# A change to a kernel

A Trainium2 kernel in raw Bass. Each change is traced through the code before it is run; then its result is given, and at the end why.

## The inputs

From the reference program:

~~~python
D_MODEL = 1024
BATCH = 1
SEQ = 256
DEPTH = 1
D_MIX = D_MODEL
D_MLSTM = D_MIX // 2
D_DIFF = D_MIX - D_MLSTM
ML_HEADS = 4
ML_HD = D_MLSTM // ML_HEADS
CONV_W = 4
CHUNK = 128
DA_HEADS = 4
DA_VD = D_DIFF // DA_HEADS
DA_QD = DA_VD // 2
Q_BLOCK = 128
REL_BUCKETS = 32
REL_MAX_DIST = 128
N_GROUPS = 4
EXP_PER_GROUP = 8
N_EXPERTS = N_GROUPS * EXP_PER_GROUP
TOP_K_FINE = 2
D_FF_EXP = 512
EPS = 1e-6
SUBLN_EPS = 1e-5
IN_COLS = 3 * D_MLSTM + 3 * D_DIFF
DEPTH_2 = 2
PLE_DIM = 256
D_FF = 2816
ROPE_THETA = 10000.0
RET_THETA = 10000.0
N_NORMS = 7
A_HEADS = 4
A_DK = 128
A_DV = 128
A_CHUNK = 64
B_Q_HEADS = 8
B_KV_HEADS = 2
B_HEAD_DIM = 64
B_WINDOW = 128
B_BLOCK = 128
C_HEADS = 4
C_DK = 256
C_DV = 512
C_CHUNK = 128
N_EVEN = (DEPTH_2 + 1) // 2
N_ODD = DEPTH_2 // 2
A_KW = A_HEADS * A_DK
A_VW = A_HEADS * A_DV
B_QW = B_Q_HEADS * B_HEAD_DIM
B_KW = B_KV_HEADS * B_HEAD_DIM
EVEN_IN = 2 * A_KW + 2 * A_VW + B_QW + 2 * B_KW
EVEN_OUT = A_VW + B_QW
C_KW = C_HEADS * C_DK
def setup_inputs(seed=0):
    out = dict(first_inputs(seed))
    for name, value in second_inputs(seed + 1).items():
        if name != "x":
            out[name + "_2"] = value
    return out
def setup_inputs(seed=0):
    import zlib
    import numpy as np
    out = dict(_drawn_inputs(seed))
    spreads = {}
    factors = {'b_rg': 3.401,
     'b_re': 3.521,
     'hgrn_lb_2': 6.872,
     'conv_b': 5.058,
     'm_norm_g': 3.312,
     'm_skip': 12.664,
     'da_norm_g': 2.976,
     'norm2_g': 2.815}
    for name, (base, spread) in spreads.items():
        noise = np.random.default_rng([zlib.crc32(name.encode()), seed]).standard_normal(out[name].shape)
        drawn = base * np.exp(spread * noise) if base else spread * noise
        out[name] = __import__('jax').numpy.asarray(drawn.astype(out[name].dtype))
    for name, factor in factors.items():
        out[name] = (out[name] * factor).astype(out[name].dtype)
    return out
~~~

## The kernel

This version passes the check below. Parts that the changes do not touch are left out, as marked.

~~~python
from contextlib import ExitStack
import numpy as np
import concourse.bass as bass
from concourse import mybir
ALU = mybir.AluOpType
ACT = mybir.ActivationFunctionType
F32 = mybir.dt.float32
F32R = mybir.dt.float32r
I32 = mybir.dt.int32
AX = mybir.AxisListType.X
P = 128
T = 256
NT = T // P
D = 1024
KC = D // P
UNIT = 2048
RING = 6
# ... lines 18 to 26 left out
EPS = 1e-6
# ... lines 28 to 41 left out
def _tables():
# ... lines 43 to 45 left out
    always = _table([
# ... lines 47 to 51 left out
        ("tie", np.concatenate([4 - np.arange(4), 8 - np.arange(8)])[None, :] * np.ones((P, 1))),
# ... lines 53 to 82 left out
ALWAYS_NAMES = ("ident", "fold", "mask3", "before", "slot", "tie")
def two_block_kernel(nc, a, out):
# ... lines 85 to 88 left out
    with ctx:
# ... lines 90 to 92 left out
        def sig(name):
            if name not in signals:
                signals[name] = ctx.enter_context(nc.semaphore(name))
            return signals[name]
        ring_at = (nc.sbuf_base + 31) // 32 * 32
        raw = sb("raw", [P, RING, UNIT])
        wl = nc.alloc_sbuf_tensor_at("wl", [P, RING, UNIT], F32R, offset=ring_at)
        wh = sb("wh", [P, RING, UNIT], F32R)
        ah = sb("ah", [P, 16, T], F32R)
        al = sb("al", [P, 16, T], F32R)
        x = sb("x", [P, NT, D])
        arena = sb("arena", [P, 12288])
# ... lines 105 to 107 left out
        gb = sb("gb", [P, D])
        vrow = gb[:, 0:256]
        vcol = sb("vcol", [P, 256])
        sm = sb("sm", [P, 176])
        nrounds_i = sb("nrounds_i", [1, 8], I32)
        acc = ctx.enter_context(nc.psum_tensor("acc", [P, 4, 512], F32))
        pw = ctx.enter_context(nc.psum_tensor("pw", [P, 4, 512], F32))
        def cst(name):
            c0, n = COLS[name]
            if name in ALWAYS_NAMES:
                return cA[:, c0:c0 + n]
            return cB[:, c0:c0 + n]
        ident = cst("ident")
# ... lines 121 to 155 left out
        silu_s = arena[:, 8192:8448]
        hid_s = arena[:, 8448:8704]
        zr = ctx.enter_context(nc.sbuf_tensor("zr", [P, P], F32R))
        sel = ctx.enter_context(nc.sbuf_tensor("sel", [P, NT, CAP], F32R))
        h2h = ah[:, 0:8, :].rearrange("p c t -> p (c t)").rearrange("p (t k f) -> p t k f", t=NT, k=KC)
        h2l = al[:, 0:8, :].rearrange("p c t -> p (c t)").rearrange("p (t k f) -> p t k f", t=NT, k=KC)
        xg = ah[:, 8:12, :].rearrange("p c t -> p (c t)").rearrange("p (k s) -> p k s", k=KC)
        hid = al[:, 8:10, :].rearrange("p c t -> p (c t)").rearrange("p (c s) -> p c s", c=4)
        sinks = sm[:, 160:168]
        qs, fk, ga = arena[:, 0:1024], arena[:, 1024:2048], arena[:, 2048:3072]
        qb, kb = arena[:, 3072:4096], arena[:, 4096:4352]
        ia = arena[:, 4352:5376].rearrange("p (t n) -> p t n", t=NT)
        vb = arena[:, 5376:5632].rearrange("p (t n) -> p t n", t=NT)
        qr, kr = arena[:, 5632:6656], arena[:, 6656:7168]
        kd, bsum, eb, ks = (arena[:, 7680 + 1024 * k:8704 + 1024 * k] for k in range(4))
        oh = bsum.rearrange("p (t h d) -> p t h d", t=NT, h=NH)
        swl = [scr[:, 384 * k:384 * (k + 1)] for k in range(2)]
        swt = [scr[:, 768 + 384 * k:768 + 384 * (k + 1)] for k in range(2)]
        vo = arena[:, 4096:8192].rearrange("p (t n) -> p t n", t=NT)
        go = arena[:, 8192:12288]
        oo = arena[:, 0:4096].rearrange("p (g d) -> p g d", g=8)
        ratt = [scr[:, 512 + 384 * k:896 + 384 * k] for k in range(2)]
# ... lines 178 to 183 stand in the diff
        pt = arena[:, 2048:2560].rearrange("p (t n) -> p t n", t=NT)
        def cols_unit(w, c0):
            return w[:, c0:c0 + 256].rearrange("(k p) n -> p k n", p=P)
        def rows_unit(w, k0):
            return w[k0 * P:(k0 + 2) * P, :].rearrange("(k p) n -> p k n", p=P)
        block = ctx.enter_context(nc.Block())
        UA = {"in": 0, "out": 12}
        NA = 16
        UB, n = {}, 0
        for l in range(2):
            for name, count in (("ffn1", 33), ("mix_in", 11 if l == 0 else 24), ("mix_out", 4 if l == 0 else 8),
                                ("ffn2", 33), ("ple_gate", 4), ("ple_proj", 1)):
                UB[(l, name)] = n
                n += count
        def norm_col(l, n, c):
            k = (l * 7 + n) * KC + c
            return vcol[:, k:k + 1]
        def small_col(k):
            return vcol[:, P + k:P + k + 1]
        V_CW, V_CB, V_MG, V_SK, V_DA, V_LB, V_HG, V_RG = 0, 16, 20, 24, 28, 29, 37, 38
        class Waits:
            def __init__(self, eng):
                self.eng, self.seen = eng, {}
            def more(self, name, n=1):
                self.seen[name] = self.seen.get(name, 0) + n
                self.eng.wait_ge(sig(name), self.seen[name])
# ... lines 210 to 212 left out
        def _(sp):
            w = Waits(sp)
            def load(ep, u, src, it=0, shape="p k n -> p (k n)"):
                sp.wait_ge(sig(f"{ep}_used"), it * RING + (u + 1))
                if not isinstance(it, int):
                    sp.wait_ge(sig("x_loaded"), 16)
                slot = u % RING
# ... lines 220 to 283 left out
        def _(pool):
# ... lines 285 to 287 left out
            def gain(vec, offset):
                small(gb[:, :], bass.AP(vec.tensor, offset, [[0, P], [1, D]]), "gain_loaded")
# ... lines 290 to 322 left out
            def onehots(i, nxt):
# ... lines 324 to 332 left out
                for t in range(NT):
                    pool.tensor_scalar(sel[:, t, :], cst("slot")[:, 0:CAP], now[:, t:t + 1], 1.0,
# ... lines 335 to 337 left out
                for t in range(NT):
                    pool.tensor_scalar(selg[:, t, :], cst("slot"), now[:, 2 + t:3 + t], now[:, 4 + t:5 + t],
# ... lines 340 to 350 left out
            for l in range(2):
                w.more("gain_free")
                gain(a["norm_g_2"], (l * 7 + 1) * D)
# ... lines 354 to 364 left out
                gain(a["norm_g_2"], (l * 7 + 3) * D)
# ... lines 366 to 371 left out
                gain(a["norm_g_2"], (l * 7 + 5) * D)
# ... lines 373 to 375 left out
                gain(a["norm_g_2"], (l * 7 + 6) * D)
# ... lines 377 to 390 left out
        def _(pe):
# ... lines 392 to 400 left out
            def features(ep, u, bank, lo=0, n=2, it=0, per=0):
                unit_ready(ep, u, it, per)
                s = u % RING
# ... lines 404 to 409 left out
            def tokens(ep, u, bank, c0=0, n=256, at=0):
                unit_ready(ep, u)
                s = u % RING
# ... lines 413 to 418 left out
            def rows(ep, u, chunk, start, stop, it=0, per=0):
                unit_ready(ep, u, it, per)
                s = u % RING
                for kk in range(2):
                    for t in range(NT):
                        for half in range(2):
                            c = kk * D + half * 512
# ... lines 426 to 439 left out
            pe.sem_inc(sig("a_used"), RING)
# ... lines 441 to 447 left out
            def project(u):
# ... lines 449 to 451 left out
                last.then_inc(sig("a_used"), 1)
# ... lines 453 to 456 left out
            mm(acc[0:NH, 3, 0:384], relb[0:33, :], cst("buckets")[0:33, :]).then_inc(sig("psum_for_dve"), 1)
            w.more("lam_prod")
            mm(acc[:, 1, 16:18], cst("mask3")[0:64, P:2 * P], sm[0:64, 88:90]).then_inc(sig("psum_for_act"), 1)
# ... lines 460 to 490 left out
            for h in range(NH):
                last = mm(acc[:, 2 + h // 2, (h % 2) * T:(h % 2 + 1) * T], cst(f"sel{h}")[0:NH, :], mx_row)
# ... lines 493 to 520 left out
            turn_heads(ob, acc[:, 0:2, :])
            for h in range(NH):
                for c in range(2):
                    b = pw[:, 2 * (h % 2) + c, :]
                    if h >= 2 and c == 0:
                        w.more("pairs_used")
                    q = pF[64 * c:64 * c + 64, F_Q + h * T:F_Q + (h + 1) * T]
                    k = pF[64 * c:64 * c + 64, F_K + h * T:F_K + (h + 1) * T]
                    mm(b[:, 0:P], q[:, 0:P], k[:, 0:P])
                    last = mm(b[:, P:P + T], q[:, P:T], k)
                last.then_inc(sig("pairs_ready"), 1)
                if h >= 2:
                    diff_out(w, mm, pe, h - 2)
            diff_out(w, mm, pe, NH - 2)
            diff_out(w, mm, pe, NH - 1)
            w.passed("pairs_used", 2)
            w.more("heads_copied", 2)
            w.more("act_ready", 4)
            rows("a", 12, 0, True, False)
            rows("a", 13, 2, False, False)
            turn_heads(ob2, pw[:, 0:2, :])
            w.more("act_ready", 4)
# ... lines 543 to 548 stand in the diff
            for t in range(NT):
                for c in range(KC):
                    last = mm(acc[:, 0, t * 36:(t + 1) * 36], h2T[:, c, t * P:(t + 1) * P], wr[:, c, :], c == 0, c == KC - 1)
            last.then_inc(sig("psum_for_dve"), 1)
            w.more("masks")
            ones = cst("mask3")[:, P:2 * P]
            mm(acc[:, 1, 0:32], cst("before"), masks[:, 0, :])
            mm(acc[:, 1, 32:64], cst("before"), masks[:, 1, :], True, False)
            mm(acc[:, 1, 32:64], ones, masks[:, 0, :], False, True)
            mm(acc[:, 1, 64:96], ones, masks[:, 0, :], True, False)
            mm(acc[:, 1, 64:96], ones, masks[:, 1, :], False, True).then_inc(sig("psum_for_dve"), 1)
            def zero(bank):
                return mm(bank.rearrange("p (a n) -> p a n", a=4), zr[:, :], zr[:, :].unsqueeze(1).broadcast_to([P, 4, P]), True, False)
            def gather(bank):
                for k in range(4 * bank, 4 * bank + 4):
                    for part, src in enumerate((h2h, h2l)):
                        c = (k % 4) * P + part * CAP
                        for t in range(NT):
                            last = mm(pw[:, bank, c:c + CAP], src[:, t, k, :], sel[:, t, :], t == 0, t == 1)
                last.then_inc(sig("gathered_low" if bank == 0 else "gathered"), 1)
            def scatter(t, half):
                for part in (ydh, ydl):
                    last = mm(acc[:, 2 * t + half, :], selT[:, t * P:(t + 1) * P], part[:, half * 512:(half + 1) * 512], False, False)
                return last
            w.more("h2_split", 2)
            w.more("sel_ready", 2)
            w.more("zr")
            gather(0)
            gather(1)
            w.more("positions_read")
            pe.wait_ge(sig("xg_ready"), 2)
            for b in range(4):
                zero(acc[:, b, :])
            for b in range(2):
                last = zero(pw[:, b, :])
# ... lines 584 to 590 stand in the diff
                pe.wait_ge(sig("xg_ready"), i * 2 + 2)
                for j in range(4):
                    if j == 2:
                        pe.wait_ge(sig("selT_ready"), i * 2 + 2)
                    unit_ready("m", j, i, 6)
                    for kk in range(4):
                        k = 4 * (j % 2) + kk
                        for part in (wh, wl):
                            last = mm(pw[:, 2 + j // 2, :], xg[:, k, :], part[:, j % RING, kk * 512:(kk + 1) * 512],
                                      k == 0 and part is wh, k == KC - 1 and part is wl)
                    last.then_inc(sig("m_used"), 1)
                pe.wait_ge(sig("sel_ready"), i * 2 + 4)
                pe.wait_ge(sig("yd_ready"), i + 1)
                gather(0)
                scatter(0, 0)
                scatter(0, 1)
                pe.wait_ge(sig("gus_ready"), i * 2 + 2)
                for gu in range(2):
                    for c in range(4):
                        last = mm(pw[:, 2, (gu * 4 + c) * CAP:(gu * 4 + c + 1) * CAP],
                                  gus[:, gu * 512 + c * P:gu * 512 + (c + 1) * P], cst("fold"))
                last.then_inc(sig("folded"), 1)
# ... lines 613 to 621 left out
                for j in range(4, 6):
                    unit_ready("m", j, i, 6)
                    for cc in range(2):
                        c = 2 * (j - 4) + cc
                        for half in range(2):
                            for part in (wh, wl):
                                last = mm(pw[:, half, :], hid[:, c, :],
                                          part[:, j % RING, cc * D + half * 512:cc * D + (half + 1) * 512],
                                          c == 0 and part is wh, c == 3 and part is wl)
                    last.then_inc(sig("m_used"), 1)
# ... lines 632 to 638 left out
            pe.wait_ge(sig("m_used"), total * 6 + RING)
            pe.sem_inc(sig("b_used"), RING)
# ... lines 641 to 681 left out
            def even():
# ... lines 683 to 697 left out
                for c in range(4):
                    mm(acc[:, c // 2, (c % 2) * T:(c % 2 + 1) * T], cst("rot"), qb[:, c * T:(c + 1) * T])
                for g in range(2):
                    mm(acc[:, 2, g * T:(g + 1) * T], cst(f"dup{g}"), kb)
                    last = mm(acc[:, 3, g * T:(g + 1) * T], cst(f"duprot{g}"), kb)
# ... lines 703 to 838 left out
        @block.scalar
        def _(act):
            w = Waits(act)
            def split(ep, u, it=0, per=0):
                act.wait_ge(sig(f"{ep}_landed{u % RING}"), 16 * ((per // RING) * it + (u // RING + 1)))
                act.activation(wh[:, u % RING, :], raw[:, u % RING, :], ACT.Copy).then_inc(sig(f"{ep}_hi"), 1)
            def used(ep, u, it=0, per=0):
                act.wait_ge(sig(f"{ep}_used"), per * it + (u + 1 + RING))
            def rms(scale=1.0, bias=0.0, src=None, n=2):
                w.more("meansq_ready")
                act.activation(sm[:, 12:12 + n], sm[:, 10:10 + n] if src is None else src, ACT.Sqrt,
                               scale=scale, bias=bias).then_inc(sig("rms_ready"), 1)
            def norm_in(col):
                rms()
                w.more("rstd_ready")
                act.activation(scr[:, D:2 * D], x[:, 1, :], ACT.Copy, scale=sm[:, 15:16]).then_inc(sig("xn_ready"), 1)
                highs(col, KC)
            def highs(col, n, chunk=0):
                for c in range(n):
                    if c % 2 == 0:
                        w.more("turned")
                    src = pw[:, c // 2, (c % 2) * T:(c % 2 + 1) * T]
# ... lines 861 to 866 stand in the diff
            w.more("psum_for_act")
            act.activation(vcol[:, :], acc[:, 2, 0:T], ACT.Copy).then_inc(sig("vcol"), 1)
            w.more("vcol")
            highs(lambda c: vcol[:, 112 + c:113 + c], KC)
            def evac_in(u):
                used("a", u)
                src = pw[:, u % 4, :]
                if u in (4, 5):
                    act.activation(pF[:, u * 512:(u + 1) * 512], src, ACT.Sigmoid).then_inc(sig("proj_evac"), 1)
                elif u < 10:
                    act.activation(pF[:, u * 512:(u + 1) * 512], src, ACT.Copy).then_inc(sig("proj_evac"), 1)
                else:
                    act.activation(vd[:, :, (u - 10) * 256:(u - 9) * 256], src.rearrange("p (t n) -> p t n", t=NT),
                                   ACT.Copy).then_inc(sig("proj_evac"), 1)
            for u in range(12):
                split("a", u)
                if u >= 2:
                    evac_in(u - 2)
                if u == 6:
                    w.more("psum_for_act")
                    act.activation(sm[:, 90:92], acc[:, 1, 16:18], ACT.Exp).then_inc(sig("act_result"), 1)
                    w.more("dve_result")
# ... lines 889 to 893 left out
            act.activation(scr[0:NH, 1024:1280], scr[0:NH, 1280:1536], ACT.Exp, scale=-1.0).then_inc(sig("gate_exp"), 1)
            w.more("gate_exp")
            act.activation(scr[0:NH, 1280:1536], scr[0:NH, 1024:1280], ACT.Ln, bias=1.0).then_inc(sig("act_result"), 1)
# ... lines 897 to 904 left out
            for h in range(NH):
                w.more("exponents_ready")
                e = scr[:, 768 + 384 * (h % 2):768 + 384 * (h % 2 + 1)]
                act.activation(e, e, ACT.Exp, scale=-1.0).then_inc(sig("exponentials"), 1)
# ... lines 909 to 912 left out
            act.activation(sm[:, 72:80], sm[:, 64:72], ACT.Sqrt).then_inc(sig("act_result"), 1)
# ... lines 914 to 917 left out
                w.more("weights_turned_psum")
                act.activation(dmixT, acc[:, 2, 0:384], ACT.Copy).then_inc(sig("weights_turned"), 1)
                w.more("heads_ready")
                act.activation(ob2[:, :, h, :], acc[:, 3, (h % 2) * T:(h % 2 + 1) * T].rearrange("p (t d) -> p t d", t=NT),
                               ACT.Copy).then_inc(sig("heads_copied"), 1)
            for h in range(NH):
                w.more("exponents_ready", 2)
                for c in range(2):
                    k = 96 + 4 * (h % 2) + c
                    lo = dlog[h % 2]
                    act.activation(lo[:, c, 0:P], lo[:, c, 0:P], ACT.Exp, bias=sm[:, k:k + 1],
                                   accum_out=sm[:, k + 8:k + 9]).then_inc(sig("exponentials"), 1)
                    act.activation(lo[:, c, P:P + T], lo[:, c, P:P + T], ACT.Exp, bias=sm[:, k + 2:k + 3],
                                   accum_out=sm[:, k + 10:k + 11]).then_inc(sig("exponentials"), 1)
                if h >= 1:
                    diff_copies(h - 1)
            diff_copies(NH - 1)
            w.more("dve_result")
            act.activation(sm[:, 72:80], sm[:, 64:72], ACT.Sqrt).then_inc(sig("act_result"), 1)
            w.more("heads_turned", 2)
            w.more("lam")
            for h in range(NH):
# ... lines 940 to 952 stand in the diff
            act.activation(rt[:, 82:84], rt[:, 82:84], ACT.Exp).then_inc(sig("act_result"), 1)
            act.wait_ge(sig("gathered_low"), 1)
            act.activation(xg[:, 0:4, :], pw[:, 0, :].rearrange("p (k s) -> p k s", k=4), ACT.Copy).then_inc(sig("xg_ready"), 1)
# ... lines 956 to 963 stand in the diff
                act.wait_ge(sig("m_used"), i * 6 + RING)
                act.wait_ge(sig("selT_ready"), i * 2 + 2)
                act.activation(ydh.rearrange("p (b n) -> p b n", b=2), pw[:, 0:2, :], ACT.Copy, scale=slot_gate).then_inc(sig("yd_high"), 1)
                split("m", 4, i, 6)
                act.wait_ge(sig("m_used"), i * 6 + (2 + RING))
                act.activation(gus[:, 0:512], pw[:, 2, :], ACT.Copy).then_inc(sig("gus_ready"), 1)
                split("m", 5, i, 6)
                act.wait_ge(sig("m_used"), i * 6 + (4 + RING))
                act.activation(gus[:, 512:1024], pw[:, 3, :], ACT.Copy).then_inc(sig("gus_ready"), 1)
                split("m", 6, i, 6)
                act.wait_ge(sig("gathered_low"), i + 2)
                act.activation(xg[:, 0:4, :], pw[:, 0, :].rearrange("p (k s) -> p k s", k=4), ACT.Copy).then_inc(sig("xg_ready"), 1)
                act.wait_ge(sig("folded"), i + 1)
                act.activation(silu_s, pw[:, 2, 0:256], ACT.Silu).then_inc(sig("silu"), 1)
                act.wait_ge(sig("hid_s"), i + 1)
                act.activation(hid[:, :, 0:CAP], hid_s.rearrange("p (c s) -> p c s", c=4), ACT.Copy).then_inc(sig("hid_high"), 1)
                split("m", 7, i, 6)
            total = nr * E + E
            act.wait_ge(sig("m_used"), total * 6 + RING)
            act.wait_ge(sig("selT_ready"), total * 2 + 2)
            act.activation(ydh.rearrange("p (b n) -> p b n", b=2), pw[:, 0:2, :], ACT.Copy, scale=slot_gate).then_inc(sig("yd_high"), 1)
            act.wait_ge(sig("m_hi"), total * 6 + 2)
            act.sem_inc(sig("b_hi"), 2)
# ... lines 987 to 994 stand in the diff
            def norm_in(col):
                sqrt_table()
                for t in range(NT):
                    w.more("x_new")
                    act.activation(junk[:, t, :], x[:, t, :], ACT.Square, accum_out=sm[:, 10 + t:11 + t]).then_inc(sig("act_step"), 1)
                    w.more("act_step")
                    act.activation(sm[:, 12 + t:13 + t], sm[:, 10 + t:11 + t], ACT.Sqrt, scale=1.0 / D,
                                   bias=eps_col(1.0)).then_inc(sig("rms_ready"), 1)
                highs(col, KC)
            def ffn(l, n, idx):
                u0, done = UB[(l, f"ffn{n}")], idx * FB
                norm_in(lambda c: norm_col(l, 4 * (n - 1), c))
                def activate(par, it, b):
                    act.wait_ge(sig("b_used"), it * 6 + (u0 + (3 * b + 1 if b else 2) + RING))
                    act.activation(scr[:, par * 512:(par + 1) * 512], pw[:, 2 * par, :], ACT.Silu).then_inc(sig("ff_silu"), 1)
                    act.wait_ge(sig("ff_hid"), it * 2 + (done + b + 1))
                    act.activation(ah[:, 8 + 2 * par:10 + 2 * par, :].rearrange("p c t -> p (c t)"),
                                   scr[:, 1024 + par * 512:1536 + par * 512], ACT.Copy).then_inc(sig("ff_high"), 1)
                silu_table()
                with act.Fori(0, 5) as it:
                    for par in range(2):
# ... lines 1016 to 1024 left out
            def residual_rms(u, factor):
                sqrt_table()
                if u is not None:
                    used("b", u)
                for t in range(NT):
# ... lines 1030 to 1036 left out
                    act.activation(junk[:, t, :].rearrange("p (b n) -> p b n", b=2), src,
                                   ACT.Square, accum_out=sm[:, 10 + t:11 + t]).then_inc(sig("squares"), 1)
                w.passed("gained", 2 if u is None else 1)
                w.more("squares", 2)
                act.activation(sm[:, 12:14], sm[:, 10:12], ACT.Sqrt, scale=factor / D, bias=eps_col(factor)).then_inc(sig("rms_ready"), 1)
            def eps_col(factor):
                return sm[:, 169:170] if factor == 4.0 else sm[:, 168:169]
            def trig(l):
# ... lines 1045 to 1047 left out
                act.activation(cos, trig_in[l], ACT.Sin, scale=0.5).then_inc(sig("act_result"), 1)
            def ple(l):
                w.passed("x_new", 2)
# ... lines 1051 to 1062 left out
            def even():
# ... lines 1064 to 1083 left out
                for j in range(3, 11):
# ... lines 1085 to 1089 left out
                    if j == 8:
# ... lines 1091 to 1093 left out
                        act.activation(ks, bsum, ACT.Exp, scale=-1.0).then_inc(sig("act_result"), 1)
# ... lines 1095 to 1101 left out
                for h in range(8):
                    k = 96 + 8 * (h % 2)
                    w.more("exponents_ready")
                    for t, (c0, n) in enumerate(((0, P), (P, T))):
                        e = swl[h % 2][:, c0:c0 + n]
                        act.activation(e, e, ACT.Exp, bias=sm[:, k + t:k + t + 1], accum_out=sm[:, k + 2 + t:k + 3 + t]).then_inc(sig("exponentials"), 1)
                    act.activation(sm[:, k + 4:k + 6], sm[:, k:k + 2], ACT.Exp, bias=sinks[:, h:h + 1]).then_inc(sig("exponentials"), 1)
# ... lines 1109 to 1120 left out
                act.activation(sm[:, 72:80], sm[:, 64:72], ACT.Sqrt).then_inc(sig("act_result"), 1)
# ... lines 1122 to 1126 left out
            def odd():
# ... lines 1128 to 1147 left out
                for h in range(NH):
                    w.more("heads_ready")
                    for t in range(NT):
                        g = t * 4 + h
                        act.activation(oo[:, g, :], pw[:, 2 + t, :], ACT.Copy).then_inc(sig("ro_saved"), 1)
                        act.activation(scr[:, 1536:2048], pw[:, 2 + t, :], ACT.Square, accum_out=sm[:, 136 + g:137 + g]).then_inc(sig("ro_copied"), 1)
                        w.more("ro_copied")
                    act.activation(sm[:, 144 + h:152:4], sm[:, 136 + h:144:4], ACT.Sqrt, scale=1.0 / 512,
                                   bias=eps_col(1.0)).then_inc(sig("act_result"), 1)
# ... lines 1157 to 1169 left out
        def _(dve):
            w = Waits(dve)
            def then(ins, name="dve_step", n=1):
                ins.then_inc(sig(name), 1)
                w.more(name, n)
            def split(ep, u, it=0, per=0):
                dve.wait_ge(sig(f"{ep}_hi"), per * it + (u + 1))
                dve.tensor_tensor(wl[:, u % RING, :], raw[:, u % RING, :], wh[:, u % RING, :].bitcast(F32),
                                  ALU.subtract).then_inc(sig(f"{ep}_lo"), 1)
            def mean_square(eps=EPS):
                for t in range(NT):
                    dve.tensor_tensor_reduce(scr[:, t * D:(t + 1) * D], x[:, t, :], x[:, t, :], 1.0 / D, eps,
                                             ALU.mult, ALU.add, sm[:, 10 + t:11 + t]).then_inc(sig("dve_step"), 1)
                w.more("dve_step", 2)
                dve.sem_inc(sig("meansq_ready"), 1)
            def norm_in(col):
                mean_square()
                w.more("rms_ready")
                then(dve.reciprocal(sm[:, 14:16], sm[:, 12:14]))
                dve.sem_inc(sig("rstd_ready"), 1)
                dve.tensor_scalar(scr[:, 0:D], x[:, 0, :], sm[:, 14:15], None, ALU.mult).then_inc(sig("xn_ready"), 1)
# ... lines 1191 to 1207 left out
            mean_square()
            w.more("rms_ready")
            then(dve.reciprocal(sm[:, 14:16], sm[:, 12:14]))
            dve.sem_inc(sig("rstd_ready"), 1)
            dve.tensor_scalar(scr[:, 0:D], x[:, 0, :], sm[:, 14:15], None, ALU.mult).then_inc(sig("xn_ready"), 1)
# ... lines 1213 to 1218 left out
            def convolution():
                w.more("proj_evac", 2)
                for s in range(4):
                    for c in range(4):
                        src, dst = pF[:, F_C + c * T:F_C + (c + 1) * T], cact[:, c * T:(c + 1) * T]
                        tap = small_col(V_CW + (3 - s) * 4 + c)
                        if s == 0:
                            ins = dve.tensor_scalar(dst, src, tap, small_col(V_CB + c), ALU.mult, ALU.add)
                        else:
                            ins = dve.scalar_tensor_tensor(dst[:, s:T], src[:, 0:T - s], tap, dst[:, s:T], ALU.mult, ALU.add)
# ... lines 1229 to 1231 left out
            def lam():
                w.more("act_result")
                then(dve.tensor_tensor(sm[:, 92:93], sm[:, 90:91], sm[:, 91:92], ALU.subtract))
                then(dve.tensor_scalar(sm[:, 92:93], sm[:, 92:93], LAM0, None, ALU.add))
                then(dve.tensor_scalar(sm[:, 93:94], small_col(V_DA), 1.0 - LAM0, None, ALU.mult))
                dve.sem_inc(sig("lam"), 1)
            def gate_rows():
# ... lines 1239 to 1242 left out
                then(dve.tensor_scalar(f, acc[0:NH, 0, T:2 * T], gbias[0:NH, 1:2], None, ALU.add), n=2)
                then(dve.tensor_scalar(g_abs, f, -1.0, None, ALU.mult))
                dve.tensor_tensor(g_abs, f, g_abs, ALU.max).then_inc(sig("dve_result"), 1)
                dve.tensor_scalar(g_i, acc[0:NH, 0, 0:T], gbias[0:NH, 0:1], None, ALU.add).then_inc(sig("dve_step"), 1)
# ... lines 1247 to 1250 left out
                then(dve.tensor_tensor_scan(fsum, ones_row, f, 0.0, ALU.mult, ALU.add))
                then(dve.tensor_tensor(a_row, g_i, fsum, ALU.subtract))
                then(dve.tensor_tensor_scan(mx_row, ones_row, a_row, 0.0, ALU.mult, ALU.max))
                then(dve.tensor_tensor(nm_row, fsum, mx_row, ALU.add))
# ... lines 1255 to 1285 left out
            for h in range(NH):
# ... lines 1287 to 1290 left out
                then(dve.tensor_tensor(e, e, cst("mask3"), ALU.mult))
# ... lines 1292 to 1313 left out
            def head_rstd(src, eps):
# ... lines 1315 to 1317 left out
                dve.tensor_scalar(sm[:, 64:72], sm[:, 64:72], 1.0 / P, eps, ALU.mult, ALU.add).then_inc(sig("dve_result"), 1)
# ... lines 1319 to 1323 left out
            for h in range(NH):
# ... lines 1325 to 1328 left out
                then(dve.scalar_tensor_tensor(y, src, small_col(V_MG + h), y, ALU.mult, ALU.add))
# ... lines 1330 to 1334 left out
            def diff_soft(h):
# ... lines 1336 to 1339 left out
                for t, (c0, n) in enumerate(((0, P), (P, T))):
                    bias = btile[:, h, T - n:T].unsqueeze(1).broadcast_to([P, 2, n])
                    dve.scalar_tensor_tensor(lo[:, :, c0:c0 + n], b[:, :, c0:c0 + n], 64 ** -0.5, bias, ALU.mult, ALU.add).then_inc(sig("dve_step"), 1)
# ... lines 1343 to 1354 left out
                then(dve.reciprocal(sm[:, 112:116], sm[:, k + 8:k + 12]))
                then(dve.tensor_scalar(sm[:, 113:116:2], sm[:, 113:116:2], sm[:, 92:93], None, ALU.mult))
                for t, (c0, n) in enumerate(((0, P), (P, T))):
                    dve.tensor_scalar(lo[:, 1, c0:c0 + n], lo[:, 1, c0:c0 + n], sm[:, 113 + 2 * t:114 + 2 * t], None, ALU.mult).then_inc(sig("dve_step"), 1)
                w.more("dve_step", 2)
                if h >= 1:
                    w.more("weights_turned_psum")
                for t, (c0, n) in enumerate(((0, P), (P, T))):
                    dve.scalar_tensor_tensor(dmix[:, c0:c0 + n], lo[:, 0, c0:c0 + n], sm[:, 112 + 2 * t:113 + 2 * t],
                                             lo[:, 1, c0:c0 + n], ALU.mult, ALU.subtract).then_inc(sig("dve_step"), 1)
                w.more("dve_step", 2)
                dve.sem_inc(sig("weights_ready"), 1)
            dve.sem_inc(sig("btile_used"), 1)
            w.passed("weights_turned_psum", 1)
            w.passed("heads_ready", 4)
            w.more("heads_copied", 4)
            obf2 = ob2.rearrange("p t h d -> p (t h) d")
            head_rstd(obf2, SUBLN_EPS)
            w.more("heads_turned")
            for h in range(NH):
                if h % 2 == 0:
                    w.more("high", 2)
# ... lines 1377 to 1386 stand in the diff
            dve.memset(rt[:, 72:84], 0.0).then_inc(sig("dve_step"), 1)
# ... lines 1388 to 1394 stand in the diff
            for t in range(NT):
                dve.scalar_tensor_tensor(h2[:, t, :], x[:, t, :], sm[:, 14 + t:15 + t], gb[:, :], ALU.mult, ALU.mult).then_inc(sig("h2_ready"), 1)
            w.more("h2_ready", 2)
            dve.sem_inc(sig("gain_free"), 1)
            for t in range(NT):
                w.more("h2_high")
# ... lines 1401 to 1406 stand in the diff
            for t in range(NT):
                dve.tensor_tensor(lr[:, t, :], acc[:, 0, t * 36:(t + 1) * 36], br, ALU.add).then_inc(sig("dve_step"), 1)
            w.more("dve_step", 2)
            def r3(c0, n):
                return rt[:, c0:c0 + NT * n].rearrange("p (t n) -> p t n", t=NT)
            def wide(col, n):
                return col.unsqueeze(2).broadcast_to([P, NT, n])
            def first_max(src, n, top, hot, tie):
                then(dve.tensor_reduce(top, src, AX, ALU.max))
                then(dve.tensor_tensor(hot, src, wide(top, n), ALU.is_equal))
                then(dve.tensor_tensor(hot, hot, tie.unsqueeze(1).broadcast_to([P, NT, n]), ALU.mult))
                then(dve.tensor_reduce(rt[:, 84:86], hot, AX, ALU.max))
                then(dve.tensor_tensor(hot, hot, wide(rt[:, 84:86], n), ALU.is_equal))
            tie4, tie8 = cst("tie")[:, 0:4], cst("tie")[:, 4:12]
            lg, le = lr[:, :, 0:4], lr[:, :, 4:36]
            gtop, ghot = rt[:, 86:88], r3(88, 4)
            first_max(lg, 4, gtop, ghot, tie4)
            then(dve.tensor_tensor(r3(72, 4), lg, wide(gtop, 4), ALU.subtract))
            dve.sem_inc(sig("dve_result"), 1)
            prod = rt[:, 96:160]
            for t in range(NT):
                dve.tensor_tensor(prod[:, t * 32:(t + 1) * 32].rearrange("p (g j) -> p g j", g=4), le[:, t, :].rearrange("p (g j) -> p g j", g=4),
# ... lines 1429 to 1435 left out
            then(dve.scalar_tensor_tensor(rest, hot1, NEG, sel8, ALU.mult, ALU.add))
# ... lines 1437 to 1442 left out
            then(dve.tensor_scalar(rt[:, 230:232], rt[:, 82:84], 1.0, None, ALU.add))
# ... lines 1444 to 1447 left out
            then(dve.tensor_tensor(both, hot1, hot2, ALU.add))
            then(dve.tensor_tensor(hot1, hot1, wide(rt[:, 230:232], 8), ALU.mult))
            then(dve.tensor_tensor(hot2, hot2, wide(rt[:, 232:234], 8), ALU.mult))
            then(dve.tensor_tensor(hot1, hot1, hot2, ALU.add))
            for t in range(NT):
                g4 = ghot[:, t, :].unsqueeze(2).broadcast_to([P, 4, 8])
                for val, dst in ((both, masks), (hot1, gate_all)):
                    dve.tensor_tensor(dst[:, t, 0:32].rearrange("p (g j) -> p g j", g=4), g4,
                                      val[:, t, :].unsqueeze(1).broadcast_to([P, 4, 8]), ALU.mult).then_inc(sig("dve_step"), 1)
            w.more("dve_step", 4)
            dve.sem_inc(sig("masks"), 1)
            w.more("psum_for_dve")
            for t in range(NT):
                dve.scalar_tensor_tensor(pos_all[:, t, 0:32], masks[:, t, :], -BIG, acc[:, 1, t * 32:(t + 1) * 32], ALU.mult, ALU.add).then_inc(sig("dve_step"), 1)
            then(dve.tensor_reduce(rt[:, 256:257], acc[:, 1, 64:96], AX, ALU.max), n=3)
            dve.sem_inc(sig("positions_read"), 1)
            for r in range(1, ROUNDS):
                dve.tensor_scalar(pos_all[:, :, r * 32:(r + 1) * 32], pos_all[:, :, 0:32], -float(r * CAP), None, ALU.add).then_inc(sig("dve_step"), 1)
                dve.tensor_copy(gate_all[:, :, r * 32:(r + 1) * 32], gate_all[:, :, 0:32]).then_inc(sig("dve_step"), 1)
                dve.tensor_scalar(rt[:, 256 + r:257 + r], rt[:, 256:257], r * CAP + 0.5, None, ALU.is_gt).then_inc(sig("dve_step"), 1)
            w.more("dve_step", 3 * (ROUNDS - 1))
            dve.sem_inc(sig("positions_ready"), 1)
            then(dve.reduce_sum(rt[:, 260:261], rt[:, 257:256 + ROUNDS], AX))
            then(dve.tensor_copy(nrounds_i[0:1, 0:1], rt[0:1, 260:261]))
            dve.sem_inc(sig("rounds_ready"), 1)
# ... lines 1473 to 1480 stand in the diff
                dve.scalar_tensor_tensor(ydl.rearrange("p (b n) -> p b n", b=2), pw[:, 0:2, :], slot_gate,
                                         ydh.bitcast(F32).rearrange("p (b n) -> p b n", b=2), ALU.mult, ALU.subtract).then_inc(sig("yd_ready"), 1)
            with dve.Fori(0, nr * E + E) as i:
                for j in range(2, 6):
                    split("m", j, i, 6)
                    if j == 3:
                        lower_output(i)
                dve.wait_ge(sig("silu"), i + 1)
                dve.tensor_tensor(hid_s, silu_s, pw[:, 2, 256:512], ALU.mult).then_inc(sig("hid_s"), 1)
                dve.wait_ge(sig("hid_high"), i + 1)
                dve.tensor_tensor(hid[:, :, CAP:P], hid_s.rearrange("p (c s) -> p c s", c=4), hid[:, :, 0:CAP].bitcast(F32),
                                  ALU.subtract).then_inc(sig("hid_ready"), 1)
                dve.wait_ge(sig("gathered"), i + 2)
                dve.tensor_copy(xg[:, 4:8, :], pw[:, 1, :].rearrange("p (k s) -> p k s", k=4)).then_inc(sig("xg_ready"), 1)
                split("m", 6, i, 6)
                dve.wait_ge(sig("selT_done"), i + 2)
                dve.wait_ge(sig("scattered"), i + 1)
                dve.tensor_scalar(selT, pw[:, 3, 0:T], 0.0, None, ALU.is_gt).then_inc(sig("selT_ready"), 1)
                dve.tensor_reduce(slot_gate, pw[:, 3, 0:T], AX, ALU.max).then_inc(sig("selT_ready"), 1)
                split("m", 7, i, 6)
            total = nr * E + E
# ... lines 1502 to 1505 left out
            for t in range(NT):
                dve.tensor_tensor(x[:, t, :].rearrange("p (b n) -> p b n", b=2), x[:, t, :].rearrange("p (b n) -> p b n", b=2),
                                  acc[:, 2 * t:2 * t + 2, :], ALU.add).then_inc(sig("dve_step"), 1)
            w.more("dve_step", 2)
            mean_square()
            w.more("rms_ready")
            then(dve.reciprocal(sm[:, 14:16], sm[:, 12:14]))
            w.more("gain_loaded", 16)
            for t in range(NT):
                dve.scalar_tensor_tensor(x[:, t, :], x[:, t, :], sm[:, 14 + t:15 + t], gb[:, :], ALU.mult, ALU.mult).then_inc(sig("x_new"), 1)
            w.more("x_new", 2)
# ... lines 1517 to 1521 left out
            def norm_in(col, late=None):
                for t in range(NT):
                    w.more("rms_ready")
# ... lines 1525 to 1529 left out
            def add_normed(src, u):
                if u is not None:
                    dve.wait_ge(sig("b_used"), u + 1 + RING)
                w.more("gain_loaded", 16)
                g2 = gb[:, :].rearrange("p (b n) -> p b n", b=2)
                for t in (1, 0):
                    if t == 0 and u is not None:
                        w.more("squares")
                    dve.tensor_tensor(scr[:, t * D:(t + 1) * D].rearrange("p (b n) -> p b n", b=2), src(t), g2,
# ... lines 1539 to 1542 left out
                w.more("rms_ready")
                then(dve.reciprocal(sm[:, 14:16], sm[:, 12:14]))
                for t in range(NT):
                    dve.scalar_tensor_tensor(x[:, t, :], scr[:, t * D:(t + 1) * D], sm[:, 14 + t:15 + t], x[:, t, :],
                                             ALU.mult, ALU.add).then_inc(sig("x_new"), 1)
                w.more("x_new", 2)
# ... lines 1549 to 1571 left out
            def ple(l):
# ... lines 1573 to 1582 left out
                dve.wait_ge(sig("b_used"), u0 + 5 + RING)
# ... lines 1584 to 1588 left out
            def trig(l, freq):
# ... lines 1590 to 1595 left out
                then(dve.tensor_scalar(k, ang, 1.0 / TWO_PI, magic, ALU.mult, ALU.add))
# ... lines 1597 to 1599 left out
                for c in (c1, c2, TWO_PI - c1 - c2):
                    then(dve.scalar_tensor_tensor(ang, k, -c, ang, ALU.mult, ALU.add))
# ... lines 1602 to 1605 left out
                then(dve.tensor_scalar(cos, cos, -2.0, 1.0, ALU.mult, ALU.add))
            def even():
# ... lines 1608 to 1610 left out
                trig(0, cst("freq_b"))
                dve.tensor_tensor(sm[:, 120:124], vcol[:, P + V_LB:P + V_LB + 4], vcol[:, P + V_LB + 4:P + V_LB + 8], ALU.subtract).then_inc(sig("dve_result"), 1)
                w.more("act_result")
                then(dve.tensor_scalar(sm[:, 128:132], sm[:, 124:128], -1.0, 1.0, ALU.mult, ALU.add))
                def log_sums():
                    w.more("act_result")
                    dve.tensor_scalar(fk, fk, -1.0, 1.0, ALU.mult, ALU.add).then_inc(sig("dve_step"), 1)
                    for g in range(16):
                        dve.tensor_tensor_scan(bsum[:, g * 64:(g + 1) * 64], cst("mask3")[:, P:P + 64], kd[:, g * 64:(g + 1) * 64],
                                               0.0, ALU.mult, ALU.add).then_inc(sig("dve_step"), 1)
# ... lines 1621 to 1641 left out
                for j in range(3, 11):
                    split("b", u0 + j)
                    if j == 6:
                        w.more("proj_evac", 4)
                        for h in range(NH):
                            f = fk[:, h * T:(h + 1) * T]
                            dve.tensor_scalar(f, f, sm[:, 128 + h:129 + h], sm[:, 124 + h:125 + h], ALU.mult, ALU.add).then_inc(sig("dve_step"), 1)
# ... lines 1649 to 1668 left out
                dve.tensor_tensor(qr, qr, tmp, ALU.add).then_inc(sig("dve_step"), 1)
                dve.tensor_tensor(kr, kr, scr[:, 1024:1536], ALU.add).then_inc(sig("dve_step"), 1)
                w.more("dve_step", 2)
                dve.sem_inc(sig("roped"), 1)
                def soft(h):
# ... lines 1674 to 1678 left out
                    then(dve.scalar_tensor_tensor(lo, pw[:, h % 2, 0:384], 64 ** -0.5, cst("band3"), ALU.mult, ALU.add))
# ... lines 1680 to 1685 left out
                for h in range(8):
# ... lines 1687 to 1690 left out
                    then(dve.tensor_tensor(sm[:, k + 2:k + 4], sm[:, k + 2:k + 4], sm[:, k + 4:k + 6], ALU.add))
# ... lines 1692 to 1704 left out
                for h in range(NH):
# ... lines 1706 to 1708 left out
                    then(dve.tensor_tensor(swl[h % 2], pw[:, h % 2, 0:384], cst("mask3"), ALU.mult))
# ... lines 1710 to 1723 left out
            def odd():
# ... lines 1725 to 1727 left out
                trig(1, cst("freq_c"))
                _, _, cos, sin = rope[1]
                def turn(c):
# ... lines 1731 to 1739 left out
                    dve.tensor_tensor(x2, x2, t2, ALU.add).then_inc(sig("dve_step"), 1)
# ... lines 1741 to 1795 left out
def kernel(**inputs):
# ... lines 1797 to 1806 left out
    out = nc.dram_tensor("out", (1, T, D), F32, kind="ExternalOutput").ap()
    two_block_kernel(nc, aps, out)
    return run_bass_kernel_spmd(nc, [arrays], core_ids=[0]).results[0]["out"]
~~~

## The check

Each version is built for the chip and then run in the instruction-level simulator with its race detector on. The run must end, and the outputs must be finite and agree with the reference within bounds. A version can fail by a data race, a semaphore race, a deadlock, NaN or inf, wrong values, a read of memory that it has not written, or a refusal by the build. The simulator fills memory that was never written with NaN and refuses most reads of bytes that still belong to an earlier tile.

## Change 1, to the kernel above

~~~diff
--- before.py
+++ after.py
@@ -178,6 +178,7 @@
         rope = ((arena[:, 7168:7424], arena[:, 7680:7936], arena[:, 7168:7424], arena[:, 7424:7680]),
                 (scr[:, 512:768], scr[:, 768:1024], scr[:, 0:256], scr[:, 256:512]))
         trig_in = (arena[:, 7936:8192], scr[:, 1024:1280])
+        junk1 = arena[:, 8192:10240].rearrange("p (t d) -> p t d", t=NT)
         junk = arena[:, 4096:6144].rearrange("p (t d) -> p t d", t=NT)
         diag = arena[:, 6144:6400].rearrange("p (t n) -> p t n", t=NT)
         sg = arena[:, 0:2048].rearrange("p (t d) -> p t d", t=NT)
@@ -543,6 +544,7 @@
             rows("a", 14, 4, False, False)
             rows("a", 15, 6, False, True)
             pe.wait_ge(sig("a_used"), NA + RING)
+            pe.sem_inc(sig("m_used"), RING)
             turn_tokens(h2, "h2_ready", 2)
             w.more("h2T", 4)
             w.more("router", 64)
@@ -584,7 +586,6 @@
             last.then_inc(sig("zeroed"), 1)
             w.more("zeroed")
             pe.sem_inc(sig("selT_done"), 1)
-            pe.sem_inc(sig("m_used"), RING)
             pe.wait_ge(sig("rounds_ready"), 1)
             nr = pe.value_load(nrounds_i[0:1, 0:1], min_val=0, max_val=ROUNDS - 1)
             with pe.Fori(0, nr * E + E) as i:
@@ -861,6 +862,8 @@
                     act.activation(ah[:, chunk + c, :], src, ACT.Copy, scale=1.0 if col is None else col(c)).then_inc(sig("high"), 1)
             def silu_table():
                 act.activation(sm[:, 170:171], cst("tie")[:, 0:1], ACT.Silu)
+            def sqrt_table():
+                act.activation(sm[:, 171:172], cst("tie")[:, 0:1], ACT.Sqrt)
             rms()
             w.more("rstd_ready")
             act.activation(scr[:, D:2 * D], x[:, 1, :], ACT.Copy, scale=sm[:, 15:16]).then_inc(sig("xn_ready"), 1)
@@ -940,13 +943,20 @@
                 act.activation(ah[:, 4 + h, :], pw[:, h // 2, (h % 2) * T:(h % 2 + 1) * T], ACT.Copy,
                                scale=sm[:, 93:94]).then_inc(sig("high"), 1)
             split("a", 15)
-            rms()
+            sqrt_table()
+            for t in range(NT):
+                w.more("x_new")
+                act.activation(junk1[:, t, :], x[:, t, :], ACT.Square, accum_out=sm[:, 10 + t:11 + t]).then_inc(sig("act_step"), 1)
+            w.more("act_step", 2)
+            act.activation(sm[:, 12:14], sm[:, 10:12], ACT.Sqrt, scale=1.0 / D, bias=sm[:, 168:169]).then_inc(sig("rms_ready"), 1)
             for b in range(4):
                 w.more("turned")
                 act.activation(h2T[:, 2 * b:2 * b + 2, :], pw[:, b, :].rearrange("p (c t) -> p c t", c=2), ACT.Copy).then_inc(sig("h2T"), 1)
             for t in range(NT):
                 src = h2[:, t, :].rearrange("p (f k) -> p k f", k=KC)
                 act.activation(h2h[:, t, :, :], src, ACT.Copy).then_inc(sig("h2_high"), 1)
+            split("m", 0)
+            split("m", 1)
             w.more("dve_result")
             act.activation(rt[:, 72:82], rt[:, 72:82], ACT.Exp).then_inc(sig("act_result"), 1)
             w.more("dve_result")
@@ -956,8 +966,7 @@
             act.wait_ge(sig("rounds_ready"), 1)
             nr = act.value_load(nrounds_i[0:1, 0:1], min_val=0, max_val=ROUNDS - 1)
             silu_table()
-            split("m", 0)
-            split("m", 1)
+            w.more("zeroed")
             with act.Fori(0, nr * E + E) as i:
                 split("m", 2, i, 6)
                 split("m", 3, i, 6)
@@ -987,8 +996,6 @@
             act.sem_inc(sig("b_landed0"), 16)
             act.sem_inc(sig("b_landed1"), 16)
             rms()
-            def sqrt_table():
-                act.activation(sm[:, 171:172], cst("tie")[:, 0:1], ACT.Sqrt)
             def ahead(u, n):
                 for j in range(n):
                     split("b", u + j)
@@ -1377,10 +1384,6 @@
                 dve.scalar_tensor_tensor(al[:, 4 + h, :], pw[:, h // 2, (h % 2) * T:(h % 2 + 1) * T], sm[:, 93:94],
                                          rd[:, 4 + h, :], ALU.mult, ALU.subtract).then_inc(sig("act_ready"), 1)
             split("a", 15)
-            dve.wait_ge(sig("a_used"), NA + RING)
-            for t in range(NT):
-                then(dve.tensor_tensor(x[:, t, :].rearrange("p (b n) -> p b n", b=2), x[:, t, :].rearrange("p (b n) -> p b n", b=2),
-                                       acc[:, 2 * t:2 * t + 2, :], ALU.add))
             dve.memset(zr[:, :].bitcast(F32), 0.0).then_inc(sig("zr"), 1)
             dve.memset(selT.bitcast(F32), 0.0).then_inc(sig("selT_ready"), 1)
             dve.memset(slot_gate, 0.0).then_inc(sig("selT_ready"), 1)
@@ -1388,7 +1391,11 @@
             dve.memset(pos_all, 0.0).then_inc(sig("dve_step"), 1)
             dve.memset(gate_all, 0.0).then_inc(sig("dve_step"), 1)
             w.more("dve_step", 3)
-            mean_square()
+            dve.wait_ge(sig("a_used"), NA + RING)
+            for t in range(NT):
+                xt = x[:, t, :].rearrange("p (b n) -> p b n", b=2)
+                dve.tensor_tensor(xt, xt, acc[:, 2 * t:2 * t + 2, :], ALU.add).then_inc(sig("x_new"), 1)
+            w.more("x_new", 2)
             w.more("rms_ready")
             then(dve.reciprocal(sm[:, 14:16], sm[:, 12:14]))
             w.more("gain_loaded", 16)
@@ -1401,6 +1408,8 @@
                 src = h2[:, t, :].rearrange("p (f k) -> p k f", k=KC)
                 hi = h2h[:, t, :, :]
                 dve.tensor_tensor(h2l[:, t, :, :], src, hi.bitcast(F32), ALU.subtract).then_inc(sig("h2_split"), 1)
+            split("m", 0)
+            split("m", 1)
             w.more("psum_for_dve")
             w.more("router", 64)
             lr = rt[:, 0:72].rearrange("p (t n) -> p t n", t=NT)
@@ -1473,8 +1482,6 @@
             dve.wait_ge(sig("gathered"), 1)
             dve.tensor_copy(xg[:, 4:8, :], pw[:, 1, :].rearrange("p (k s) -> p k s", k=4)).then_inc(sig("xg_ready"), 1)
             nr = dve.value_load(nrounds_i[0:1, 0:1], min_val=0, max_val=ROUNDS - 1)
-            split("m", 0)
-            split("m", 1)
             def lower_output(i):
                 dve.wait_ge(sig("yd_high"), i + 1)
                 dve.wait_ge(sig("selT_ready"), i * 2 + 2)
~~~

### Trace

1. The diff, hunk by hunk.
   - `junk1` is a new view, arena columns 8192:10240, as [P, 2, 1024].
   - PE: `pe.sem_inc(sig("m_used"), RING)` moves from after `zeroed` to just after `a_used >= NA + RING`.
   - ACT: the definition of `sqrt_table` moves up.
   - ACT: `rms()` becomes a table touch, two Squares into `junk1` gated by `x_new`, and a Sqrt whose bias is `sm[:, 168:169]`.
   - ACT: `split("m", 0)` and `split("m", 1)` move up to follow `h2_high`; `w.more("zeroed")` is added before the loop.
   - DVE: the residual add moves below the memsets and signals `x_new`; `mean_square()` goes.
   - DVE: the two m splits move up to follow `h2_split`.

2. Is the ring free when `m_used` rises early? The ring is `raw`, with `wl` placed at `ring_at`, so `wl` appears to share its bytes, while `wh` is separate. PE first waits for `a_used` 16 + 6 = 22. The initial `pe.sem_inc(sig("a_used"), RING)` gives 6 and sixteen units give one each, so 22 needs unit 15's last matmul. Its wl and wh reads are then complete, and MATMULs complete in program order by the Trainium skill's TensorE page. Every ACT and DVE split of an a unit preceded its matmuls. SP's `m_used >= it * RING + (u + 1)` asks 1 to 6 on the first trip, all met by 6. DMA into slots 0 to 5 overwrites dead a units only. No printed line puts another buffer in the ring.

3. Who relied on the late `m_used`? In the loop, ACT waits `i * 6 + RING`, which is 6 at i=0, then reads `pw[:, 0:2, :]` for `ydh`. That 6 formerly came after the zeroing of `pw` banks 0 and 1; now it comes before. The added `w.more("zeroed")` replaces it: `last.then_inc(sig("zeroed"), 1)` sits on the final zero matmul, and a wait for 1 stands before the Fori. DVE reads these banks in `lower_output` only after `yd_high`, which follows ACT's read. At i=1 the threshold is 12, reached by six unit increments after the initial 6, as before. The final `total * 6 + RING` keeps its total.

4. Can the `zeroed` wait lock? Zeroing needs `positions_read` and `xg_ready` 2. ACT gives its `xg_ready` before `value_load`, so before the new wait; DVE gives the other after `gathered`. Neither is behind `zeroed`. It closes.

5. `x_new` counts. DVE adds 2 and waits 2; at the end of the block it adds 2 more and its `Waits` object asks 4. ACT waits 1 and 2 here, and the second block's `norm_in` asks 3 and 4, which match the later two. At wait 1 the t=0 add has finished; at 2 the t=1 add. Both increments come from one in-order engine, so each threshold has one meaning. `act_step` is incremented twice and waited by 2, and `Waits` carries the offset forward. `rms_ready` stays one for one. `meansq_ready` loses one increment and one wait together. The removed `then` calls take their `dve_step` waits with them, and the three memsets still answer `w.more("dve_step", 3)`.

6. Data path of the norm. Accumulating Squares give sums in `sm[:, 10:12]`; Sqrt with scale 1/1024 and bias EPS gives the same quantity as the former mean square that already included EPS. DVE's reciprocal waits for `rms_ready`. The Squares are ACT reads of SBUF and legal. DVE does not alter x until after the expert loop.

7. Is `sm[:, 168:169]` written by then? Its writer is left out. `eps_col` names it, and the second block's ACT `norm_in` uses it after waiting for `x_new` and its own `act_step`. A DVE write placed after the old final `x_new` adds would have been unordered there, so it has to precede those adds. The hidden lines 1502 to 1505 remain a possible late place, but a setup write is more consistent. This does not become a finding.

8. Does `junk1` hit live data? It is 2048 columns, inside the 12288 of arena. The named views `silu_s` and `hid_s` at 8192:8704 are written in the later expert loop. First-block PE readers are done through `a_used`, and DVE's earlier work is done through `x_new`. `pos_all`, `gate_all` and `rt`, memset by DVE before the Squares, have hidden addresses. No printed line gives an overlap.

9. Can the early splits wait for ever? ACT's `split("m", 0)` needs `m_landed0 >= 16`; DVE's needs `m_hi >= 1` from ACT. PE raised `m_used` before `turn_tokens`, so SP's load wait can be met. The danger is SP: if its first m load stood behind `rounds_ready`, DVE would be held in its split before producing `rounds_ready`, and all would stop. SP's lines 220 to 283 are left out. Round zero runs whatever nr is, since the count is `nr * E + E`, so its loads need no nr in principle; the printed lines give no such wait on SP. This stays the greatest uncertainty.

10. PSUM near the moved add. DVE reads `acc` banks 0 to 3 after `a_used` 22. PE's next write there is the router into `acc[:, 0]`, after h2 was turned, which depends on `h2_ready` and hence on the add. The ACT reads of `pw` for h2T are gated by `turned`. No bank is shared without order.

11. Early split writes. ACT writes `wh` slots 0 and 1 and DVE rewrites `wl` in the raw bytes after `m_hi`; PE reads them only through `unit_ready("m", j, i, 6)`. Counts of `m_hi` and `m_lo` are unchanged in order: units 0 and 1 outside, then 2 to 7 per trip.

12. Weighing. No certain fault appears. The riskiest new access is ACT's first read of `pw` banks 0 and 1 with `m_used` already 6, closed by `w.more("zeroed")`. The residual risk is a hang through SP's unseen load order, then an overlap of `junk1`. The forecast is that the version passes.

Verdict before the run: it passes the check (chance of passing: 66 in 100).

### Result

The version passed the check.

## Why change 1 passed

A near version failed with a data race:

~~~text
PsumBankConflict: PSUM bank conflict (core 0): Activation READ(pw) and the earlier PE WRITE(pw) both use PSUM bank 5, partitions 0-31, and nothing orders them: the earlier instruction is PE instruction #885 and engine Activation is only synchronized with PE instructions through #869.
Prior Instruction I-1752 :  PE Matmult out=[dt.float32@pw_set+960:[[2048, 128], [1, 64]]] in=[dt.float32r@sel_set+64:[[128, 128], [1, 64]], dt.float32r@al_set+1920:[[4096, 128], [1, 128]]] start_tensor_calc=False stop_tensor_calc=True tile_size=(128, 128) tile_position=(0, 0)  update:S[gathered]++1
[cut]
~~~

From that version to this one:

~~~diff
--- before.py
+++ after.py
@@ -967,4 +967,5 @@
             nr = act.value_load(nrounds_i[0:1, 0:1], min_val=0, max_val=ROUNDS - 1)
             silu_table()
+            w.more("zeroed")
             with act.Fori(0, nr * E + E) as i:
                 split("m", 2, i, 6)
~~~

`pe.sem_inc(sig("m_used"), RING)` now runs before both `gather` calls and the zeroing. ACT's first-trip wait for `m_used` at `i * 6 + RING` = 6 therefore no longer places its `ydh` read of `pw[:, 0:2, :]` after those PE writes. The `selT_ready` wait for 2 does not either, since DVE's two early increments can meet it.

The near version lacks only `w.more("zeroed")`. Its message names PE #885, which updates `gathered`: the last matmul of `gather(1)`. Offset 960 is 512 + 448, so column 448 of `pw` bank 1, reported as bank 5 because `acc` takes four banks. ACT was ordered only through #869, sixteen matmuls earlier, which fits `gathered_low` from `gather(0)`. The ACT instruction is not printed; the `ydh` activation is the likely reader.

In the passing version `zeroed` is attached to the last zero matmul, behind both gathers on PE. The Trainium skill's PSUM page says matmuls start and complete in program order, so one wait covers them all. It cannot lock: PE's zeroing needs `positions_read` and `xg_ready` 2, and ACT gives its share of `xg_ready` before this wait.

The rule, from the message and the PSUM page: two engines on one bank and quadrant need an order.

On a chip. No chip run of this version is shown, and a pass in the simulator leaves that open.

The trace in hindsight. Step 3 decided it: it saw that the threshold of 6 now came before the zeroing and that the wait for `zeroed` replaced the lost order. It named only the zero writes; the near run's message shows the last `gather(1)` matmul as the unordered write, and the same wait covers that. Steps 7, 8 and 9 rested on left-out lines: the writer of `sm[:, 168:169]`, the hidden arena addresses and SP's load order. The pass settles in the simulator that the early splits do not hang, that the bias is written before its read, and that no fault arises from `junk1`.

To carry over. When a semaphore increment is moved earlier, list every wait that used it as proof of the work it formerly followed, and check that each first-trip reader of those PSUM banks has another wait on that work.
